# A change to a kernel

A Trainium2 kernel in raw Bass. Each change is traced through the code before it is run; then its result is given, and at the end why.

## The inputs

From the reference program:

~~~python
D_MODEL = 1024
BATCH = 1
SEQ = 512
DEPTH = 1
HEAD_DIM = 64
LRU_WIDTH = D_MODEL // 2
LRU_BLOCKS = 8
LRU_BLOCK_DIM = LRU_WIDTH // LRU_BLOCKS
CONV_WIDTH = 4
LRU_C = 8.0
NSA_HEADS = D_MODEL // 128
NSA_KV_HEADS = 2
NSA_GROUP = NSA_HEADS // NSA_KV_HEADS
NSA_WIDTH = NSA_HEADS * HEAD_DIM
NSA_KV_WIDTH = NSA_KV_HEADS * HEAD_DIM
CMP_LEN = 32
CMP_STRIDE = 16
SLC_LEN = 64
N_SELECT = 16
WINDOW = 512
SLC_Q_CHUNK = 32
FOX_HEADS = D_MODEL // 128
FOX_WIDTH = FOX_HEADS * HEAD_DIM
Q_BLOCK = 128
D_MIX = LRU_WIDTH + NSA_WIDTH + FOX_WIDTH
IN_SPLITS = (LRU_WIDTH, LRU_WIDTH,
             NSA_WIDTH, NSA_KV_WIDTH, NSA_KV_WIDTH, NSA_KV_WIDTH, NSA_KV_WIDTH, NSA_KV_WIDTH, NSA_KV_WIDTH,
             3 * NSA_HEADS, NSA_WIDTH,
             FOX_WIDTH, FOX_WIDTH, FOX_WIDTH, FOX_HEADS, FOX_WIDTH)
D_IN = sum(IN_SPLITS)
IN_OFFSETS = tuple(int(o) for o in np.cumsum(IN_SPLITS)[:-1])
NORM_EPS = 1e-6
NEG_INF = -1e30
FORCE_SCORE = 1e9
def setup_inputs(seed: int = 0) -> dict:
    key = jax.random.key(seed)
    ks = jax.random.split(key, 22)
    f32 = jnp.float32
    def nrm(k, shape, scale):
        return jax.random.normal(k, shape, f32) * scale
    L = DEPTH
    a0 = jax.random.uniform(ks[10], (L, LRU_WIDTH), f32, 0.9, 0.999)
    return {
        'x': nrm(ks[0], (BATCH, SEQ, D_MODEL), 1.0),
        'norm_g': 1.0 + nrm(ks[1], (L, D_MODEL), 0.1),
        'w_in': nrm(ks[2], (L, D_MODEL, D_IN), D_MODEL ** -0.5),
        'w_out': nrm(ks[3], (L, D_MIX, D_MODEL), D_MIX ** -0.5),
        'conv_w': nrm(ks[4], (L, CONV_WIDTH, LRU_WIDTH), CONV_WIDTH ** -0.5),
        'conv_b': nrm(ks[5], (L, LRU_WIDTH), 0.02),
        'lru_wa': nrm(ks[6], (L, LRU_BLOCKS, LRU_BLOCK_DIM, LRU_BLOCK_DIM), LRU_BLOCK_DIM ** -0.5),
        'lru_ba': nrm(ks[7], (L, LRU_WIDTH), 0.1),
        'lru_wx': nrm(ks[8], (L, LRU_BLOCKS, LRU_BLOCK_DIM, LRU_BLOCK_DIM), LRU_BLOCK_DIM ** -0.5),
        'lru_bx': nrm(ks[9], (L, LRU_WIDTH), 0.1),
        'lru_lambda': jnp.log(a0) - jnp.log1p(-a0),
        'nsa_q_g': 1.0 + nrm(ks[11], (L, HEAD_DIM), 0.1),
        'nsa_k_g': 1.0 + nrm(ks[12], (L, 3, HEAD_DIM), 0.1),
        'cmp_pe_k': nrm(ks[13], (L, CMP_LEN, HEAD_DIM), 0.1),
        'cmp_pe_v': nrm(ks[14], (L, CMP_LEN, HEAD_DIM), 0.1),
        'cmp_wk': nrm(ks[15], (L, CMP_LEN, HEAD_DIM, HEAD_DIM), (CMP_LEN * HEAD_DIM) ** -0.5),
        'cmp_wv': nrm(ks[16], (L, CMP_LEN, HEAD_DIM, HEAD_DIM), (CMP_LEN * HEAD_DIM) ** -0.5),
        'nsa_gate_b': nrm(ks[17], (L, 3 * NSA_HEADS), 0.1),
        'fox_q_g': 1.0 + nrm(ks[18], (L, HEAD_DIM), 0.1),
        'fox_k_g': 1.0 + nrm(ks[19], (L, HEAD_DIM), 0.1),
        'fox_f_b': 2.0 + nrm(ks[20], (L, FOX_HEADS), 0.5),
    }
def setup_inputs(seed=0):
    import zlib
    import numpy as np
    out = dict(_drawn_inputs(seed))
    spreads = {}
    factors = {'conv_b': 3.551,
     'lru_ba': 8.0,
     'lru_bx': 8.0,
     'nsa_q_g': 8.0,
     'nsa_k_g': 8.0,
     'cmp_pe_k': 8.0,
     'cmp_pe_v': 3.499,
     'nsa_gate_b': 8.0,
     'fox_q_g': 5.491,
     'fox_k_g': 5.369}
    for name, (base, spread) in spreads.items():
        noise = np.random.default_rng([zlib.crc32(name.encode()), seed]).standard_normal(out[name].shape)
        drawn = base * np.exp(spread * noise) if base else spread * noise
        out[name] = jnp.asarray(drawn.astype(out[name].dtype))
    for name, factor in factors.items():
        out[name] = (out[name] * factor).astype(out[name].dtype)
    return out
~~~

## The kernel

This version passes the check below. Parts that the changes do not touch are left out, as marked.

~~~python
from contextlib import ExitStack
import numpy as np
import concourse.bass as bass
from concourse import mybir
F32 = mybir.dt.float32
F32R = mybir.dt.float32r
BF16 = mybir.dt.bfloat16
ACT = mybir.ActivationFunctionType
ALU = mybir.AluOpType
AX = mybir.AxisListType
P = 128
SEQ, D = 512, 1024
HD = 64
KT = D // P
NT = SEQ // P
LRU_T = 512 // P
HEADS = 8
KVH = 2
GROUP = HEADS // KVH
CMP_LEN, CMP_STRIDE = 32, 16
N_CMP = (SEQ - CMP_LEN) // CMP_STRIDE + 1
CMP_PAD = 32
CONV = 4
D_MIX = 1536
ET = D_MIX // P
EPS = 1e-6
NEG = -1e30
CHUNKS = ([("u", j) for j in range(4)] + [("kc", 0), ("vc", 0), ("ks", 0), ("kw", 0)]
# ... lines 29 to 31 left out
N_IN = len(CHUNKS)
N_STREAM = N_IN + ET
AT = {x: c for c, x in enumerate(CHUNKS)}
NORMED = [c for c, (kind, _) in enumerate(CHUNKS) if kind in ("ks", "kw", "nq", "fq", "fk")]
TOKEN_MAJOR = {"vn": 3, "vf": 2}
FG_W = HEADS + 3 * HEADS
VN_W = 2 * KVH * HD + FG_W
VN_P = VN_W // TOKEN_MAJOR["vn"]
NSA_END = AT["zl", 3] + 1
FOX_END = AT["zn", 3] + 1
RAW, HL = 3, 4
AHEAD = 3
T_LAG, V_LAG = 5, 7
VISITS = {0: (0,), 3: tuple(range(1, NT))}
TILES = (1, 2, 0, 0, 3, 1, 2, 3)
S_RING, P_RING, M_RING, R_RING = 4, 6, 8, 4
KEYS = 3 * P
PT_W = (NT - 1) * KEYS + NT * P
MIDDLE = 3
COLS = {"u": 0, "zl": 512, "nq": 1024, "kc": 1536, "vc": 1664, "ks": 1792, "vs": 1920, "kw": 2048, "vw": 2176,
        "gl": 2304, "zn": 2328, "fq": 2840, "fk": 3352, "vf": 3864, "fl": 4376, "zf": 4384}
CH = {}
# ... lines 54 to 59 left out
CH_W = _at
IDENT, BLOCK, CAUSAL, CMPMASK, CONST_W = 0, P, 2 * P, 3 * P, 3 * P + NT * CMP_PAD
FIRST_Z = AT["zn", 0]
TAIL_AT = (AT["vc", 0], AT["vc", 0], AT["ks", 0], AT["ks", 0], AT["kw", 0], AT["nq", 0], AT["vn", 0], AT["vn", 0])
OUT_ORDER = (2, 1, 0, 3)
STACK_LAG = 6
POOL_SQUARES = (1, 3, 5)
VECTOR_SQUARES = tuple(k for k in range(KT) if k not in POOL_SQUARES)
GAIN = {"ks": "ks_g", "kw": "kw_g", "nq": "nq_g", "fq": "fq_g", "fk": "fk_g"}
def program(nc, xT, x_tok, w_in, w_out, chan, const, lru_w, cmp_w, out):
    ctx = ExitStack()
    with ctx:
        def sem(name):
            return ctx.enter_context(nc.semaphore(name))
        def sb(name, shape, dt=F32, where=ctx):
            return where.enter_context(nc.sbuf_tensor(name, shape, dt))
# ... lines 76 to 91 left out
        qr = sb("qr", [P, 2, SEQ])
# ... lines 93 to 126 left out
                    u_pad = sb("u_pad", [P, LRU_T, SEQ + CONV - 1], F32, w)
                    xc = sb("xc", [P, LRU_T, SEQ], F32, w)
                    tau = sb("tau", [P, LRU_T, SEQ], F32, w)
                    ig = sb("ig", [P, LRU_T, SEQ], F32, w)
# ... lines 131 to 149 left out
        bank = [ctx.enter_context(nc.psum_tensor(f"bank{i}", [P, SEQ], F32)) for i in range(8)]
        PROJ = (bank[6], bank[0], bank[1])
        AUX_A, AUX_B, MEAN = bank[2], bank[3], bank[4]
        NORM_W = bank[5]
        SCORE = (bank[4], bank[5], bank[6], bank[0])
        PT = (bank[7], bank[1])
        PTB = len(PT)
        OUT = (bank[2], bank[3])
# ... lines 158 to 169 left out
        lru_gates, lru_sig, lru_tau = sem("lru_gates"), sem("lru_sig"), sem("lru_tau")
# ... lines 171 to 173 left out
        lru_sqrt, lru_seed = sem("lru_sqrt"), sem("lru_seed")
        lru_ix, lru_ixs, lru_h = sem("lru_ix"), sem("lru_ixs"), sem("lru_h")
        fg_sum, fg_act, gates_ready = sem("fg_sum"), sem("fg_act"), sem("gates_ready")
# ... lines 177 to 183 left out
        normed, h_ready, l_ready, stacked = sem("normed"), sem("h_ready"), sem("l_ready"), sem("stacked")
        cmp_s, cmp_shift, cmp_exp, cmp_p = sem("cmp_s"), sem("cmp_shift"), sem("cmp_exp"), sem("cmp_p")
        cmp_pT, cmp_pT_sb, cmp_o, cmp_o_read = sem("cmp_pT"), sem("cmp_pT_sb"), sem("cmp_o"), sem("cmp_o_read")
        s_ready, max_ready, p_ready = sem("s_ready"), sem("max_ready"), sem("p_ready")
        rcp_ready, p_scaled = sem("rcp_ready"), sem("p_scaled")
# ... lines 189 to 193 left out
        def chain(eng, name):
            s, n = sem(name), [0]
            def link(ins):
                n[0] += 1
                ins.then_inc(s, 1)
                eng().wait_ge(s, n[0])
            return link
        def proj_units(c):
            return sum(1 if k not in TOKEN_MAJOR else NT if j % TOKEN_MAJOR[k] == 0 else 0 for k, j in CHUNKS[:c])
        def width(c):
            return KT * VN_P if c < N_IN and CHUNKS[c][0] == "vn" else D
        def proj_bank(unit):
            first = max(proj_units(c) for c in (0, NSA_END, FOX_END) if proj_units(c) <= unit)
            return PROJ[(unit - first) % len(PROJ)]
        def wait_bank(eng, unit):
            if unit >= len(PROJ):
                eng.wait_ge(proj_read, unit - len(PROJ) + 1)
        def nth_normed(c):
            return NORMED.index(c)
        def stack_copies(c):
            return sum(0 if CHUNKS[x][0] in ("nq", "fq") else 4 for x in NORMED[:c])
        def pool_square(k):
            return (sq, work, std)[POOL_SQUARES.index(k)][:, :]
        def half_of(s):
            return slice(s * HD, (s + 1) * HD)
        def key_planes(c, s):
            kind, j = CHUNKS[c]
            if kind == "fk":
                return kh_fox[:, 2 * j + s, :], kl_fox[:, 2 * j + s, :]
            k = s + (KVH if kind == "kw" else 0)
            return kh_nsa[:, k, :], kl_nsa[:, k, :]
        def operand_parts(c, s):
            kind, j = CHUNKS[c]
            own, other = half_of(s), half_of(1 - s)
            if kind in ("nq", "fq"):
                q = (q_nsa if kind == "nq" else q_fox)[:, 2 * j + s, :]
                return q[own, :], q[other, :]
            return tuple(plane[own, :] for plane in key_planes(c, s))
        def wait_slot(eng, c):
            k = c - HL
            if k >= N_IN:
                eng.wait_ge(w_used, k - N_IN + 1)
            elif k >= 0:
                eng.wait_ge(proj_done, proj_units(k + 1))
        pairs = [("nsa", i, b) for i in range(HEADS // 2) for b in (1, 2)] + [("fox", i, 0) for i in range(HEADS // 2)]
        PAIR_UNITS = 2 * NT
        NSA_UNITS, UNITS = HEADS * PAIR_UNITS, len(pairs) * PAIR_UNITS
        def unit(u):
            w, r = divmod(u, PAIR_UNITS)
            group, i, b = pairs[w]
            return group, 2 * i + r % 2, b, TILES[r]
        def scores_of(u):
            group, h, b, _ = unit(u)
            if group == "nsa":
                k = 2 * (b - 1) + h // GROUP
                return q_nsa[:, h, :], kh_nsa[:, k, :], kl_nsa[:, k, :]
            return q_fox[:, h, :], kh_fox[:, h, :], kl_fox[:, h, :]
        def values_of(w, side):
            group, i, b = pairs[w]
            h = 2 * i + side
            if group == "nsa":
                k = 2 * (b - 1) + h // GROUP
                return v_nsa[:, :, k * HD:(k + 1) * HD]
            return v_fox[:, :, h * HD:(h + 1) * HD]
        def out_of(w):
            group, i, _ = pairs[w]
            return i + (HEADS // 2 if group == "fox" else 0)
        def by_token(ap):
            return ap.rearrange("p (t q) -> p t q", t=NT)
        def older_outputs(i):
            return (2 * (i - 4), 2 * (i - 4) + 1)
        def split_outputs(e):
            order = [x for i in range(4, 8) for x in older_outputs(i) + ((LRU_T + i - 1,) if i > 4 else ())]
            return (order + [LRU_T + 7]).index(e) + 1
        def z_raw(i):
            return qr[:, i % 2, :] if i < 4 else probs[:, i - 4, :]
        def z_gated(i):
            return sq[:, :] if i < 4 else pT[:, (i - 4) // 2, i % 2, 0:SEQ]
        def output_tile(e):
            if e < LRU_T:
                return lambda y: y[:, e, :], y_lru[:, e, :]
            i = e - LRU_T
            return lambda y: y[:, e, :], o_nsa[:, i, :]
        def copied_by_act(u):
            return unit(u)[3] >= NT - 2
        def wait_pT(eng, u):
            if copied_by_act(u):
                eng.wait_ge(pT_act, sum(copied_by_act(x) for x in range(u + 1)))
            else:
                eng.wait_ge(pT_dve, sum(not copied_by_act(x) for x in range(u + 1)))
        def wait_pT_buffer(eng, u):
            w = u // PAIR_UNITS
            if w >= 2:
                eng.wait_ge(av_done, NT * (w - 1))
        def probs_of(u, a, b):
            slot = u % P_RING
            spare = {P_RING - 2: work, P_RING - 1: std}
            return spare[slot][:, a:b] if slot in spare else probs[:, slot, a:b]
        def pT_of(u):
            t = unit(u)[3]
            return pT[:, u // PAIR_UNITS % 2, u % 2, t * KEYS:t * KEYS + (t + 1) * P]
        def steps(first, last):
            return [(s, (lambda u: u if first <= u < last else None)) for s in range(first, last + V_LAG + PAIR_UNITS)]
        def values_step(first, last, s):
            w, r = divmod(s - V_LAG - PAIR_UNITS, PAIR_UNITS)
            return (w, VISITS[r]) if r in VISITS and first <= w * PAIR_UNITS < last else None
        block = ctx.enter_context(nc.Block())
        @block.sync
        def _(sp):
            def load_w(c):
                if c >= N_STREAM:
                    return
                if c >= RAW:
                    sp.wait_ge(wl_ready, c - RAW + 1)
                src = (w_in[c] if c < N_IN else w_out[c - N_IN])[:, 0:width(c)]
                sp.dma_start(raw[:, c % RAW, 0:width(c)], src).then_inc(raw_loaded[c % RAW], 16)
            def stack(c):
                n = nth_normed(c)
                sp.wait_ge(h_ready, 2 * n + 2)
                sp.wait_ge(l_ready, n + 1)
                for s in range(2):
                    own, other = half_of(s), half_of(1 - s)
                    for plane in key_planes(c, s):
                        sp.dma_start(plane[other, :].bitcast(F32), plane[own, :].bitcast(F32)).then_inc(stacked, 16)
            def pair_up(i):
                sp.wait_ge(proj_read, proj_units(AT["kc" if i == 0 else "vc", 0]) + 1)
                if i == 1:
                    sp.wait_ge(kv_pe_ready, 1)
                for g in range(KVH):
                    half = slice(g * HD, (g + 1) * HD)
                    sp.dma_start(kv_pair[0:HD, g, :], kv_cm[half, i, :]).then_inc(kv_shifted[i], 16)
                    sp.dma_start(kv_pair[HD:P, g, 0:SEQ - 1], kv_cm[half, i, 1:SEQ]).then_inc(kv_shifted[i], 16)
            for k in range(KT):
                sp.dma_start(x_raw[:, k, :], xT[:, k, :]).then_inc(x_loaded[k], 16)
                if k == 0:
                    sp.dma_start(chn[:, :], chan).then_inc(chan_loaded, 16)
                if k == KT // 2 - 1:
                    load_w(0)
            load_w(1)
            load_w(2)
            sp.dma_start(cst[:, :], const).then_inc(const_loaded, 16)
            sp.dma_start(cmp_w_sb[:, :, :, :], cmp_w).then_inc(cmp_w_loaded, 16)
            load_w(3)
            sp.wait_ge(xl_ready, KT)
            sp.wait_ge(x_sq, len(VECTOR_SQUARES))
            sp.wait_ge(x_sq_pool, len(POOL_SQUARES))
            sp.dma_start(lru_w_sb[:, :, :, :], lru_w).then_inc(lru_w_loaded, 16)
            for c in range(4, N_STREAM + 6):
                load_w(c)
                k = c - 5
                if 0 <= k < N_IN:
                    if CHUNKS[k][0] in ("kc", "vc"):
                        pair_up(0 if CHUNKS[k][0] == "kc" else 1)
                k = c - STACK_LAG
                if 0 <= k < N_IN and CHUNKS[k][0] in ("ks", "kw", "fk"):
                    stack(k)
                if c == N_IN + 4:
                    sp.wait_ge(proj_done, proj_units(N_IN))
                    sp.dma_start(x_res[:, :, :], x_tok).then_inc(res_loaded, 16)
            for n, t in enumerate(OUT_ORDER):
                for half in range(2):
                    cols = slice(half * 512, (half + 1) * 512)
                    sp.wait_ge(out_ready, 2 * n + half + 1)
                    sp.dma_start(out[t * P:(t + 1) * P, cols], y_out[:, t, cols]).then_inc(stored, 16)
            sp.wait_ge(stored, 16 * 2 * NT)
        @block.gpsimd
        def _(pool):
            nc.gpsimd.memset(ones, 1.0).then_inc(ones_ready, 1)
            nc.gpsimd.memset(eps1[:, :], EPS)
            nc.gpsimd.memset(half_eps[:, 0:1], -0.5 * EPS)
            nc.gpsimd.memset(half_eps[:, 1:2], -32 * EPS)
            nc.gpsimd.memset(eps64[:, :], 64 * EPS)
            nc.gpsimd.memset(one1[:, :], 1.0)
            nc.gpsimd.memset(c_parts[:, :], 0.0)
            nc.gpsimd.memset(k_cmp[:, :, :], 0.0)
            nc.gpsimd.memset(mask_row[:, 0:SEQ - P], 0.0)
            nc.gpsimd.memset(v_cmp[:, :, :], 0.0)
            nc.gpsimd.memset(v_blocks[:, :, :], 0.0).then_inc(small_consts, 1)
            for k in POOL_SQUARES:
                pool.wait_ge(x_loaded[k], 16)
                nc.gpsimd.tensor_tensor(pool_square(k), x_raw[:, k, :], x_raw[:, k, :], ALU.mult).then_inc(x_sq_pool, 1)
            def scale_probs(first, last):
                for u in range(first, last):
                    group, h, b, t = unit(u)
                    q, n = u // 2, (t + 1) * P
                    pool.wait_ge(rcp_ready, q + 1)
                    p = probs_of(u, 0, n)
                    gate = gates[:, t, HEADS + 3 * h + b:HEADS + 3 * h + b + 1] if group == "nsa" else one1[:, :]
                    nc.gpsimd.tensor_scalar(p, p, rcp[:, q % R_RING, u % 2:u % 2 + 1], gate,
                                            ALU.mult, ALU.mult).then_inc(p_scaled, 1)
            pool.wait_ge(small_consts, 1)
            for c in range(N_STREAM):
                if c == NSA_END + AHEAD:
                    pool.wait_ge(gates_ready, 1)
                    scale_probs(0, NSA_UNITS)
                if c == FOX_END + AHEAD:
                    scale_probs(NSA_UNITS, UNITS)
                j = c - AHEAD - 1
                if 0 <= j < LRU_T:
                    pool.wait_ge(lru_sig, 2 * j + 2)
                    nc.gpsimd.tensor_tensor(ig[:, j, :], ig[:, j, :], xc[:, j, :], ALU.mult).then_inc(lru_ix, 1)
                j = c - AHEAD - 1 - LRU_T
                if 0 <= j < LRU_T:
                    pool.wait_ge(lru_sqrt, j + 1)
                    pool.wait_ge(lru_ix, j + 1)
                    nc.gpsimd.tensor_tensor(ig[:, j, :], ig[:, j, :], u_pad[:, j, 0:SEQ],
                                            ALU.mult).then_inc(lru_ixs, 1)
        @block.scalar
        def _(act):
            link = chain(lambda: act, "act_chain")
            def split_ahead(c):
                if c + AHEAD != AT["vn", 2]:
                    split(c + AHEAD)
            def split(c):
                if c >= N_STREAM:
                    return
                act.wait_ge(raw_loaded[c % RAW], 16 * (c // RAW + 1))
                wait_slot(act, c)
                act.activation(wh[:, c % HL, 0:width(c)], raw[:, c % RAW, 0:width(c)], ACT.Copy).then_inc(wh_ready, 1)
            def ch(name, j=0):
                return chn[:, CH[name] + j:CH[name] + j + 1]
            def rsqrt_seed(x, scale, y, y2, w, rows=P):
                big = scale != 1.0
                link(act.activation(y, x, ACT.Ln, bias=(eps64 if big else eps1)[0:rows, :], scale=scale))
                link(act.activation(y, y, ACT.Exp, scale=-0.5))
                act.activation(y2, y, ACT.Square)
                return act.activation(w, x, ACT.Identity, bias=half_eps[0:rows, int(big):int(big) + 1],
                                      scale=-0.5 * scale)
            def before(c):
                kind, j = CHUNKS[c]
                if kind == "u":
                    act.wait_ge(proj_read, proj_units(c) + 1)
                    act.activation(xc[:, j, :], u_pad[:, j, 0:SEQ], ACT.Identity, bias=ch("conv_b", j),
                                   scale=ch("conv_w", j)).then_inc(conv_first, 1)
                if kind == "zl":
                    act.wait_ge(proj_read, proj_units(c) + 1)
                    if j >= 1:
                        act.wait_ge(zl_done, j)
                    act.activation(sq[:, :], y_lru[:, j, :], ACT.Sigmoid).then_inc(zl_sig, 1)
                if c in NORMED:
                    act.wait_ge(proj_read, proj_units(c) + 1)
                    n = nth_normed(c)
                    if n >= 1:
                        act.wait_ge(norm_mean, n)
                    act.activation(sq[:, :], qr[:, n % 2, :], ACT.Square).then_inc(sq_ready, 1)
            def after(c):
                kind, j = CHUNKS[c]
                if kind == "u":
                    if j == 0:
                        act.wait_ge(csp_ready, 1)
                    act.wait_ge(lru_gates, j + 1)
                    act.activation(tau[:, j, :], AUX_A[:, :], ACT.Sigmoid, bias=ch("ba", j)).then_inc(lru_sig, 1)
                    act.activation(ig[:, j, :], AUX_B[:, :], ACT.Sigmoid, bias=ch("bx", j)).then_inc(lru_sig, 1)
                    act.wait_ge(lru_sig, 2 * j + 2)
                    act.activation(tau[:, j, :], tau[:, j, :], ACT.Tanh,
                                   scale=csp[:, 0, j:j + 1]).then_inc(lru_tau, 1)
            def norm_seeds(c):
                kind = CHUNKS[c][0]
                if c in NORMED:
                    n = nth_normed(c)
                    act.wait_ge(norm_mean, n + 1)
                    eighth = kind in ("nq", "fq")
                    if n >= 1:
                        act.wait_ge(normed, n)
                    rsqrt_seed(MEAN[:, :], 64.0 if eighth else 1.0, std[:, :], work[:, :],
                               NORM_W[:, :]).then_inc(norm_seed, 1)
            def norm_high(c):
                kind, j = CHUNKS[c]
                if c in NORMED:
                    n = nth_normed(c)
                    act.wait_ge(normed, n + 1)
                    if kind == "fq" and j == 0:
                        act.wait_ge(s_ready, NSA_UNITS)
                    for s in range(2):
                        high, _ = operand_parts(c, s)
                        act.activation(high, qr[half_of(s), n % 2, :], ACT.Copy).then_inc(h_ready, 1)
            def read_tokens(c, first, last):
                kind, j = CHUNKS[c]
                if kind not in TOKEN_MAJOR or j % TOKEN_MAJOR[kind]:
                    return
                for t in range(first, last):
                    unit = proj_units(c) + t
                    if t == 0:
                        act.wait_ge(proj_read, unit)
                        act.wait_ge(rcol_ready, 1)
                    act.wait_ge(proj_done, unit + 1)
                    dst = v_nsa[:, t, :] if kind == "vn" else v_fox[:, t, j * P:(j + 2) * P]
                    act.activation(dst, proj_bank(unit)[:, 0:VN_W if kind == "vn" else 2 * P], ACT.Copy,
                                   scale=rstd_col[:, t:t + 1]).then_inc(proj_read, 1)
            def gate_exps():
                act.wait_ge(fg_sum, 1)
                act.activation(gates[:, :, HEADS:], fg[:, :, HEADS:], ACT.Exp, scale=-1.0).then_inc(fg_act, 1)
                act.activation(gates[:, :, 0:HEADS], fg[:, :, 0:HEADS], ACT.Abs).then_inc(fg_act, 1)
                act.wait_ge(fg_act, 2)
                link(act.activation(gates[:, :, 0:HEADS], gates[:, :, 0:HEADS], ACT.Exp, scale=-1.0))
                act.activation(gates[:, :, 0:HEADS], gates[:, :, 0:HEADS], ACT.Ln, bias=one1[:, :]).then_inc(fg_act, 1)
            def place_log():
                act.wait_ge(log_T, 1)
                act.wait_ge(sel_ready, 1)
                for t in range(NT):
                    act.activation(log_f[:, t * P:(t + 1) * P], PT[0][t * FG_W:t * FG_W + HEADS, 0:P],
                                   ACT.Copy).then_inc(log_placed, 1)
            def z_gate(c):
                i = c - FIRST_Z
                act.wait_ge(proj_read, proj_units(c) + 1)
                if 1 <= i < 4:
                    act.wait_ge(y_ready, i)
                if i == 4:
                    act.wait_ge(av_done, NT * len(pairs))
                act.activation(z_gated(i), z_raw(i), ACT.Sigmoid).then_inc(z_sig, 1)
            def older_high(i):
                for e in older_outputs(i):
                    dst, src = output_tile(e)
                    act.activation(dst(yh), src, ACT.Copy).then_inc(yh_ready, 1)
            def fox_high(i):
                act.wait_ge(y_ready, i + 1)
                act.activation(yh[:, LRU_T + i, :], z_raw(i), ACT.Copy).then_inc(yh_ready, 1)
            def unit_exp(u):
                t, q = unit(u)[3], u // 2
# ... lines 513 to 523 left out
            def attention(first, last):
                for s, inside in steps(first, last):
                    u = inside(s - T_LAG)
                    if u is not None and copied_by_act(u):
                        act.wait_ge(pT_ready, u + 1)
                        wait_pT_buffer(act, u)
                        act.activation(pT_of(u), PT[u % PTB][:, 0:(unit(u)[3] + 1) * P], ACT.Copy).then_inc(pT_act, 1)
                    if inside(s) is not None:
                        unit_exp(s)
# ... lines 533 to 539 left out
            for k in range(KT):
                act.wait_ge(x_loaded[k], 16)
                act.activation(xh[:, k, :], x_raw[:, k, :], ACT.Copy, scale=ch("norm_g", k)).then_inc(xh_ready, 1)
                if k == KT // 2:
                    split(0)
            split(1)
            act.wait_ge(x_sq_used, KT)
            act.activation(rstd_bc[:, :], MEAN[:, :], ACT.Sqrt, bias=eps1[:, :], scale=1.0 / D).then_inc(std_ready, 1)
            split(2)
            for c in range(NSA_END):
                if c == AT["zl", 0]:
                    gate_exps()
                if CHUNKS[c][0] == "zl":
                    t = CHUNKS[c][1]
                    p = qr[:, t % 2, 0:HEADS * CMP_PAD]
                    act.wait_ge(cmp_shift, t + 1)
                    act.activation(p, p, ACT.Exp).then_inc(cmp_exp, 1)
                if c >= 1:
                    norm_seeds(c - 1)
                split_ahead(c)
                before(c)
                if c + AHEAD == AT["vn", 1]:
                    split(AT["vn", 2])
                read_tokens(c, 0, MIDDLE)
                if c >= 1:
                    after(c - 1)
                    norm_high(c - 1)
                read_tokens(c, MIDDLE, NT)
                if c == AT["kc", 0]:
                    act.wait_ge(lru_tau, LRU_T)
                    act.wait_ge(conv_done, LRU_T)
                    for j in range(LRU_T):
                        act.activation(u_pad[:, j, 0:SEQ], tau[:, j, :], ACT.Sqrt, scale=4.0).then_inc(lru_sqrt, 1)
                    act.preload_act_table_set("natural_log_exp_and_others")
                    for j in range(LRU_T):
                        act.wait_ge(lru_ix, j + 1)
                        link(act.activation(xc[:, j, :], tau[:, j, :], ACT.Ln, bias=one1[:, :]))
                        act.activation(xc[:, j, :], xc[:, j, :], ACT.Exp, scale=-1.0).then_inc(lru_seed, 1)
                if c == AT["nq", 0]:
                    act.wait_ge(cmp_evac, 1)
                    act.activation(k_cmp_sq[:, :, :], k_cmp[:, :, :], ACT.Square).then_inc(cmp_sq, 1)
                if c == AT["nq", 2]:
                    act.wait_ge(cmp_mean, 1)
                    rsqrt_seed(AUX_A[0:HD, 0:KVH * CMP_PAD].rearrange("p (g n) -> p g n", g=KVH), 1.0,
                               k_cmp_y[:, :, :], k_cmp_sq[:, :, :], k_cmp_w[:, :, :], HD).then_inc(cmp_std, 1)
                if c == AT["nq", 3]:
                    act.wait_ge(k_cmp_n, 1)
                    for half in (slice(0, HD), slice(HD, P)):
                        act.activation(k_cmp_h[half], k_cmp[:, :, :], ACT.Copy).then_inc(k_cmp_hr, 1)
            act.preload_act_table_set("natural_log_exp_and_others")
            attention(0, NSA_UNITS)
            for c in range(NSA_END, FOX_END):
                norm_seeds(c - 1)
                split(c + AHEAD)
                before(c)
                read_tokens(c, 0, MIDDLE)
                norm_high(c - 1)
                read_tokens(c, MIDDLE, NT)
                if c == AT["fk", 1]:
                    place_log()
                if CHUNKS[c][0] == "zn":
                    z_gate(c)
            act.preload_act_table_set("natural_log_exp_and_others")
            attention(NSA_UNITS, UNITS)
            act.wait_ge(s_ready, UNITS)
            act.wait_ge(y_ready, 4)
            for c in range(FOX_END, N_IN):
                i = c - FIRST_Z
                older_high(i)
                split(c + AHEAD)
                z_gate(c)
                if i > 4:
                    fox_high(i - 1)
            fox_high(7)
            for e in range(ET):
                split(N_IN + e + AHEAD)
        @block.vector
        def _(dve):
            link = chain(lambda: dve, "dve_chain")
            def ch(name, j=0):
                return chn[:, CH[name] + j:CH[name] + j + 1]
            def evac(c):
# ... lines 622 to 632 left out
                elif kind in ("zn", "zf"):
                    i = c - FIRST_Z
                    dst = z_raw(i)
                    if i == 0:
                        dve.wait_ge(l_ready, len(NORMED))
                    elif 2 <= i < 4:
                        dve.wait_ge(y_ready, i - 1)
                    elif i == 4:
                        dve.wait_ge(pT_ready, UNITS)
                else:
                    n = nth_normed(c)
                    dst = qr[:, n % 2, :]
                    if n >= 2:
                        dve.wait_ge(l_ready, n - 1)
                dve.tensor_tensor(dst, proj_bank(unit)[:, :], rstd_bc[:, :], ALU.mult).then_inc(proj_read, 1)
            def before(c):
                kind, j = CHUNKS[c]
                if kind in TOKEN_MAJOR:
                    return
                evac(c)
                if kind == "u":
                    for k in range(1, CONV):
                        if k == 1:
                            dve.wait_ge(conv_first, j + 1)
                        ins = dve.scalar_tensor_tensor(xc[:, j, :], u_pad[:, j, k:k + SEQ],
                                                       ch("conv_w", k * LRU_T + j), xc[:, j, :], ALU.mult, ALU.add)
                        if k < CONV - 1:
                            link(ins)
                        else:
                            ins.then_inc(conv_done, 1)
            def split_low(c):
                if c >= N_STREAM:
                    return
                dve.wait_ge(wh_ready, c + 1)
                cols = slice(0, width(c))
                dve.tensor_tensor(wl[:, c % HL, cols], raw[:, c % RAW, cols], wh[:, c % HL, cols].bitcast(F32),
                                  ALU.subtract).then_inc(wl_ready, 1)
            def lru_output(j):
                dve.wait_ge(zl_sig, j + 1)
                dve.tensor_tensor(y_lru[:, j, :], y_lru[:, j, :], sq[:, :], ALU.mult).then_inc(zl_done, 1)
                dve.wait_ge(zl_done, j + 1)
                dve.wait_ge(lru_h, j + 1)
                link(dve.tensor_tensor(y_lru[:, j, :], y_lru[:, j, :], u_pad[:, j, 0:SEQ], ALU.mult))
            def after(c):
                kind, j = CHUNKS[c]
                if c in NORMED:
                    n = nth_normed(c)
                    dve.wait_ge(norm_seed, n + 1)
                    link(dve.tensor_tensor(work[:, :], work[:, :], NORM_W[:, :], ALU.mult))
                    link(dve.scalar_tensor_tensor(std[:, :], work[:, :], 1.5, std[:, :], ALU.add, ALU.mult))
                    dve.scalar_tensor_tensor(qr[:, n % 2, :], qr[:, n % 2, :], ch(GAIN[kind]), std[:, :], ALU.mult,
                                             ALU.mult).then_inc(normed, 1)
                    for s in range(2):
                        high, low = operand_parts(c, s)
                        dve.wait_ge(h_ready, 2 * n + s + 1)
                        ins = dve.tensor_tensor(low, qr[half_of(s), n % 2, :], high.bitcast(F32), ALU.subtract)
                    ins.then_inc(l_ready, 1)
            def gate_sums():
                dve.wait_ge(proj_read, proj_units(AT["vn", 2]))
                bias = chn[:, CH["fg_b"]:CH["fg_b"] + FG_W].unsqueeze(1).broadcast_to([P, NT, FG_W])
                dve.tensor_tensor(fg[:, :, :], fg, bias, ALU.add).then_inc(fg_sum, 1)
            def branch_gates():
                dve.wait_ge(fg_act, 1)
                link(dve.tensor_scalar(gates[:, :, HEADS:], gates[:, :, HEADS:], 1.0, None, ALU.add))
                dve.reciprocal(gates[:, :, HEADS:], gates[:, :, HEADS:]).then_inc(gates_ready, 1)
                dve.wait_ge(gates_ready, 1)
            def log_sigmoid():
                f = fg[:, :, 0:HEADS]
                dve.wait_ge(fg_act, 3)
                link(dve.tensor_scalar(f, f, 0.0, None, ALU.min))
                dve.tensor_tensor(gates[:, :, 0:HEADS], f, gates[:, :, 0:HEADS], ALU.subtract).then_inc(log_ready, 1)
            def forget_gates():
                one, b = std[96:96 + HEADS, :], work[0:HEADS, :]
                mid = std[0:HEADS, :].bitcast(BF16)[:, 0:SEQ]
                dve.wait_ge(normed, len(NORMED))
                dve.wait_ge(log_placed, NT)
                link(dve.memset(one, 1.0))
# ... lines 710 to 717 left out
            def lru_tail(j, half):
                t, h, g, d = tau[:, j, :], u_pad[:, j, 0:SEQ], ig[:, j, :], xc[:, j, :]
                if half == 0:
                    dve.wait_ge(lru_seed, j + 1)
                    dve.wait_ge(lru_ixs, j + 1)
                    link(dve.scalar_tensor_tensor(h, t, 1.0, d, ALU.add, ALU.mult))
                    link(dve.scalar_tensor_tensor(d, h, 2.0, d, ALU.subtract, ALU.mult))
                    return
                link(dve.scalar_tensor_tensor(t, t, 1.0, d, ALU.subtract, ALU.mult))
                link(dve.scalar_tensor_tensor(g, g, -1.0, d, ALU.mult, ALU.mult))
                dve.tensor_tensor_scan(h, t, g, 0.0, ALU.mult, ALU.add).then_inc(lru_h, 1)
            def pair_pe(i):
                dve.wait_ge(kv_shifted[i], 64)
                if i == 1:
                    dve.wait_ge(cmp_prod, 1)
                pairs = kv_pair[:, :, :].rearrange("p g (n j two) -> p g n j two", j=8, two=2)
                for part in range(2):
                    o = CH["pe_k" if i == 0 else "pe_v"] + 8 * part
                    for g in range(KVH):
                        pe_row = chn[:, o:o + 8].unsqueeze(1).broadcast_to([P, SEQ // 16, 8])
                        ins = dve.tensor_tensor(kv_pe[:, part, g, :, :], pairs[:, g, :, :, 0], pe_row, ALU.add)
                ins.then_inc(kv_pe_ready, 1)
            def cmp_out(i):
                dve.wait_ge(cmp_prod, i + 1)
                dve.wait_ge(small_consts, 1)
                src = (AUX_A if i == 0 else AUX_B)[0:HD, 0:KVH * CMP_PAD].rearrange("p (g n) -> p g n", g=KVH)
                dve.tensor_copy((k_cmp if i == 0 else v_cmp)[:, :, 0:N_CMP], src[:, :, 0:N_CMP]).then_inc(cmp_evac, 1)
            def cmp_norm():
                dve.wait_ge(cmp_std, 1)
                kc, ks, ky, kw = (x[:, :, :].rearrange("p g n -> p (g n)") for x in (k_cmp, k_cmp_sq, k_cmp_y, k_cmp_w))
                link(dve.tensor_tensor(ks, ks, kw, ALU.mult))
                link(dve.scalar_tensor_tensor(ky, ks, 1.5, ky, ALU.add, ALU.mult))
                dve.scalar_tensor_tensor(kc, kc, ch("kcmp_g")[0:HD], ky, ALU.mult, ALU.mult).then_inc(k_cmp_n, 1)
                dve.wait_ge(k_cmp_hr, 2)
                for half in (slice(0, HD), slice(HD, P)):
                    dve.tensor_tensor(k_cmp_l[half], k_cmp[:, :, :], k_cmp_h[0:HD].bitcast(F32),
                                      ALU.subtract).then_inc(k_cmp_ready, 1)
            def cmp_values():
                dve.wait_ge(v_cmp_T, 1)
                for g in range(KVH):
                    for r in range(GROUP):
                        dve.tensor_copy(v_blocks[32 * r:32 * r + 32, g, r * HD:(r + 1) * HD],
                                        AUX_B[0:CMP_PAD, g * HD:(g + 1) * HD]).then_inc(v_cmp_ready, 1)
            def cmp_probs(t):
# ... lines 762 to 787 left out
                dve.tensor_tensor(p3, p3, rc.unsqueeze(2).broadcast_to([P, HEADS, CMP_PAD]),
                                  ALU.mult).then_inc(cmp_p, 1)
            def cmp_transposed(t):
                dve.wait_ge(cmp_pT, t + 1)
                if t == 0:
                    dve.wait_ge(normed, 6)
                if t >= 1:
                    dve.wait_ge(cmp_o, t)
                dve.tensor_copy(std[:, 0:2 * P], PT[0][:, 0:2 * P]).then_inc(cmp_pT_sb, 1)
            def cmp_out_read(t):
                dve.wait_ge(cmp_o, t + 1)
                dve.tensor_copy(o_nsa[:, :, t * P:(t + 1) * P],
                                OUT[t % 2][:, :].rearrange("p (i q) -> p i q", i=HEADS // 2)).then_inc(cmp_o_read, 1)
            def z_times_o(c):
                i = c - FIRST_Z
                z = z_raw(i)
                dve.wait_ge(pair_done, i + 1)
                dve.wait_ge(z_sig, i + 1)
                link(dve.tensor_tensor(z, z, z_gated(i), ALU.mult))
                if i < 4:
                    dve.tensor_tensor(o_nsa[:, i, :], z, o_nsa[:, i, :], ALU.mult).then_inc(y_ready, 1)
                else:
                    dve.tensor_tensor(z, z, o_fox[:, i - 4, :], ALU.mult).then_inc(y_ready, 1)
            def older_low(i):
                for e in older_outputs(i):
                    dst, src = output_tile(e)
                    dve.wait_ge(yh_ready, split_outputs(e))
                    dve.tensor_tensor(dst(yl), src, dst(yh).bitcast(F32), ALU.subtract).then_inc(yl_ready, 1)
            def fox_low(i):
                dve.wait_ge(yh_ready, split_outputs(LRU_T + i))
                dve.tensor_tensor(yl[:, LRU_T + i, :], z_raw(i), yh[:, LRU_T + i, :].bitcast(F32),
                                  ALU.subtract).then_inc(yl_ready, 1)
            def finish_pair(w):
                group, i, b = pairs[w]
                if b == 1:
                    return
                dve.wait_ge(av_done, NT * (w + 1))
                o = OUT[out_of(w) % 2][:, :]
                if group == "nsa":
                    if i == 0:
                        dve.wait_ge(cmp_o_read, NT)
                    dve.tensor_tensor(o_nsa[:, i, :], o, o_nsa[:, i, :], ALU.add).then_inc(pair_done, 1)
                else:
                    dve.tensor_copy(o_fox[:, i, :], o).then_inc(pair_done, 1)
            def attention(first, last):
                for s, inside in steps(first, last):
# ... lines 834 to 839 left out
                    if inside(s) is not None:
                        n = (unit(s)[3] + 1) * P
                        dve.wait_ge(s_ready, s + 1)
                        if s >= M_RING:
                            dve.wait_ge(p_ready, s - M_RING + 1)
# ... lines 845 to 856 left out
                    if u is not None and u % 2:
                        q = u // 2
                        dve.wait_ge(p_ready, u + 1)
                        if q >= R_RING:
                            dve.wait_ge(p_scaled, 2 * (q - R_RING) + 2)
                        dve.reciprocal(rcp[:, q % R_RING, :], rsum[:, q % R_RING, :]).then_inc(rcp_ready, 1)
                    v = values_step(first, last, s - 1)
                    if v is not None and NT - 1 in v[1]:
                        finish_pair(v[0])
            for k in range(KT):
                dve.wait_ge(x_loaded[k], 16)
                if k in VECTOR_SQUARES:
                    i = VECTOR_SQUARES.index(k)
                    if i >= 2:
                        dve.wait_ge(x_sq_used, VECTOR_SQUARES[i - 2] + 1)
                    dve.tensor_tensor(qr[:, i % 2, :], x_raw[:, k, :], x_raw[:, k, :], ALU.mult).then_inc(x_sq, 1)
                if k == 0:
                    dve.wait_ge(chan_loaded, 16)
                dve.wait_ge(xh_ready, k + 1)
                dve.scalar_tensor_tensor(xl[:, k, :], x_raw[:, k, :], ch("norm_g", k), xh[:, k, :].bitcast(F32),
                                         ALU.mult, ALU.subtract).then_inc(xl_ready, 1)
                if k == KT // 2 + 1:
                    split_low(0)
# ... lines 880 to 889 left out
            link(dve.tensor_tensor(csp[:, 0, :], csp[:, 0, :], csp[:, 1, :], ALU.add))
            dve.tensor_scalar(csp[:, 0, :], csp[:, 0, :], 4.0, None, ALU.mult).then_inc(csp_ready, 1)
            dve.wait_ge(x_sq_used, KT)
            dve.tensor_copy(mask_row[:, SEQ - P:], cst[:, CAUSAL:CAUSAL + P])
# ... lines 894 to 941 left out
            attention(NSA_UNITS, UNITS)
            dve.wait_ge(s_ready, UNITS)
            for c in range(FOX_END, N_IN):
                i = c - FIRST_Z
# ... lines 946 to 964 left out
        def _(pe):
# ... lines 966 to 1003 left out
            def head_mean(c):
                n = nth_normed(c)
                pe.wait_ge(sq_ready, n + 1)
                if n >= 1:
                    pe.wait_ge(norm_seed, n)
                pe.matmul(MEAN[:, :], block_mean, sq[:, :], start=True, stop=True).then_inc(norm_mean, 1)
            def gates_of(j):
                pe.wait_ge(conv_done, j + 1)
                if j >= 1:
                    pe.wait_ge(lru_sig, 2 * j)
                if j == 0:
                    pe.wait_ge(lru_w_loaded, 16)
                pe.matmul(AUX_A[:, :], lru_w_sb[:, 0, j, :], xc[:, j, :], start=True, stop=True)
                pe.matmul(AUX_B[:, :], lru_w_sb[:, 1, j, :], xc[:, j, :], start=True, stop=True)\
                    .then_inc(lru_gates, 1)
            def compress(i):
                pe.wait_ge(kv_pe_ready, i + 1)
                pe.wait_ge(cmp_w_loaded, 16)
                dst = (AUX_A if i == 0 else AUX_B)[0:HD, 0:KVH * CMP_PAD].rearrange("p (g n) -> p g n", g=KVH)
                for j in range(CMP_LEN // 2):
                    part = j // 8
                    mm = pe.matmul(dst[:, :, 0:N_CMP], cmp_w_sb[:, i, j, :],
                                   kv_pe[:, part, :, part:part + N_CMP, j % 8],
                                   start=(j == 0), stop=(j == CMP_LEN // 2 - 1))
                mm.then_inc(cmp_prod, 1)
            def cmp_scores(t):
                if t == 0:
                    pe.wait_ge(k_cmp_ready, 2)
                    pe.wait_ge(l_ready, 6)
                    pe.wait_ge(stacked, 16 * stack_copies(6))
                    pe.wait_ge(normed, 6)
                if t >= 2:
                    pe.wait_ge(cmp_shift, t - 1)
# ... lines 1037 to 1041 left out
            def cmp_transpose(t):
                pe.wait_ge(cmp_p, t + 1)
                if t >= 1:
                    pe.wait_ge(cmp_pT_sb, t)
                for g in range(KVH):
                    mm = pe.transpose(PT[0][:, g * P:(g + 1) * P], qr[:, t % 2, g * P:(g + 1) * P], ident)
                mm.then_inc(cmp_pT, 1)
            def cmp_values(t):
                pe.wait_ge(cmp_pT_sb, t + 1)
                if t == 0:
                    pe.wait_ge(v_cmp_ready, KVH * GROUP)
                if t >= 2:
                    pe.wait_ge(cmp_o_read, t - 1)
                for i in range(HEADS // 2):
                    g, r = divmod(i, GROUP // 2)
                    mm = pe.matmul(OUT[t % 2][:, i * P:(i + 1) * P], v_blocks[:, g, r * P:(r + 1) * P],
                                   std[:, g * P:(g + 1) * P], start=True, stop=True)
                mm.then_inc(cmp_o, 1)
            def unit_scores(u):
# ... lines 1061 to 1067 left out
                if u in (2, NSA_UNITS + 2):
                    pe.wait_ge(proj_read, proj_units(NSA_END if u == 2 else FOX_END) - 1)
                if u in (3, NSA_UNITS + 3):
                    pe.wait_ge(proj_read, proj_units(NSA_END if u == 3 else FOX_END))
                dst, q = SCORE[u % S_RING], q[:, t * P:(t + 1) * P]
                if group == "fox":
                    pe.matmul(dst[:, 0:n], head_sel[:, h, :], c_parts[:, 0:n], start=True, stop=False)
                pe.matmul(dst[:, 0:n], q, kh[:, 0:n], start=(group == "nsa"), stop=False)
                pe.matmul(dst[:, 0:n], q, kl[:, 0:n], start=False, stop=True).then_inc(s_ready, 1)
            def unit_transpose(u):
                pe.wait_ge(p_scaled, u + 1)
                if u >= PTB:
                    wait_pT(pe, u - PTB)
                for j in range(unit(u)[3] + 1):
                    cols = slice(j * P, (j + 1) * P)
                    mm = pe.transpose(PT[u % PTB][:, cols], probs_of(u, j * P, (j + 1) * P), ident)
                mm.then_inc(pT_ready, 1)
# ... lines 1085 to 1126 left out
            for c in range(NSA_END):
# ... lines 1128 to 1130 left out
                if c == AT["vc", 0]:
                    pe.wait_ge(rstd_ready, 1)
                    pe.wait_ge(const_loaded, 16)
                    pe.wait_ge(lru_sig, 2 * LRU_T)
                    for t in range(NT):
                        mm = pe.transpose(AUX_B[:, t * P:(t + 1) * P], rstd_bc[:, t * P:(t + 1) * P], ident)
# ... lines 1137 to 1158 left out
            for c in range(NSA_END, FOX_END):
                if c == NSA_END + 2:
                    wait_pT(pe, NSA_UNITS - 1)
                if c > NSA_END:
                    project(c)
                if c == AT["fk", 0]:
                    wait_pT(pe, NSA_UNITS - 2)
                    pe.wait_ge(log_ready, 1)
                    pe.wait_ge(gates_ready, 1)
                    pe.transpose(PT[0][:, 0:P], gates[:, :, :].rearrange("p t c -> p (t c)"), ident).then_inc(log_T, 1)
            pe.wait_ge(l_ready, len(NORMED))
            pe.wait_ge(stacked, 16 * stack_copies(len(NORMED)))
            pe.wait_ge(normed, len(NORMED))
            pe.wait_ge(c_ready, 1)
            attention(NSA_UNITS, UNITS)
            for c in range(FOX_END, N_IN):
                if c == FOX_END + 2:
                    wait_pT(pe, UNITS - 1)
                if c > FOX_END:
                    project(c)
# ... lines 1179 to 1200 left out
def pack(x, norm_g, w_in, w_out, conv_w, conv_b, lru_wa, lru_ba, lru_wx, lru_bx, lru_lambda, nsa_q_g, nsa_k_g,
# ... lines 1202 to 1205 left out
    for c, (kind, j) in enumerate(CHUNKS):
# ... lines 1207 to 1215 left out
    def put(name, a):
        a = np.asarray(a)
        chan[0:a.shape[0], CH[name]:CH[name] + a.shape[1]] = a
# ... lines 1219 to 1225 left out
    put("fg_b", np.tile(np.concatenate([fox_f_b[0], nsa_gate_b[0]]), (P, 1)))
# ... lines 1227 to 1242 left out
def constants():
    c = np.zeros((P, CONST_W), np.float32)
    i = np.arange(P)
    c[:, IDENT:IDENT + P] = np.eye(P)
    c[:, BLOCK:BLOCK + P] = (i[:, None] // HD == i[None, :] // HD) / HD
    c[:, CAUSAL:CAUSAL + P] = np.where(i[None, :] > i[:, None], NEG, 0.0)
    n = np.arange(CMP_PAD)
    for t in range(NT):
        seen = (n[None, :] * CMP_STRIDE + CMP_LEN - 1 <= (t * P + i)[:, None]) & (n[None, :] < N_CMP)
        c[:, CMPMASK + t * CMP_PAD:CMPMASK + (t + 1) * CMP_PAD] = np.where(seen, 0.0, NEG)
    return c
def kernel(**inputs):
# ... lines 1255 to 1258 left out
    for name, a in pack(**{k: np.asarray(v) for k, v in inputs.items()}).items():
        a = np.ascontiguousarray(a)
        arrays[f"in_{name}"] = a
        args.append(nc.dram_tensor(f"in_{name}", a.shape, mybir.dt.from_np(a.dtype), kind="ExternalInput").ap())
    y = nc.dram_tensor("out_y", (SEQ, D), F32, kind="ExternalOutput").ap()
# ... lines 1264 to 1267 left out
~~~

## The check

Each version is built for the chip and then run in the instruction-level simulator with its race detector on. The run must end, and the outputs must be finite and agree with the reference within bounds. A version can fail by a data race, a semaphore race, a deadlock, NaN or inf, wrong values, a read of memory that it has not written, or a refusal by the build. The simulator fills memory that was never written with NaN and refuses most reads of bytes that still belong to an earlier tile.

## Change 1, to the kernel above

~~~diff
--- before.py
+++ after.py
@@ -381,23 +381,37 @@
                     gate = gates[:, t, HEADS + 3 * h + b:HEADS + 3 * h + b + 1] if group == "nsa" else one1[:, :]
                     nc.gpsimd.tensor_scalar(p, p, rcp[:, q % R_RING, u % 2:u % 2 + 1], gate,
                                             ALU.mult, ALU.mult).then_inc(p_scaled, 1)
+            def norm_high(c):
+                kind, j = CHUNKS[c]
+                n = nth_normed(c)
+                pool.wait_ge(normed, n + 1)
+                if kind == "fq" and j == 0:
+                    pool.wait_ge(s_ready, NSA_UNITS)
+                for s in range(2):
+                    high, _ = operand_parts(c, s)
+                    pool.wait_ge(lru_ixs, LRU_T)
+                    if c >= NORMED[6]:
+                        pool.wait_ge(p_scaled, NSA_UNITS)
+                    if 2 * n + s:
+                        pool.wait_ge(h_ready, 2 * n + s)
+                    nc.gpsimd.tensor_copy(high, qr[half_of(s), n % 2, :]).then_inc(h_ready, 1)
             pool.wait_ge(small_consts, 1)
-            for c in range(N_STREAM):
-                if c == NSA_END + AHEAD:
-                    pool.wait_ge(gates_ready, 1)
-                    scale_probs(0, NSA_UNITS)
-                if c == FOX_END + AHEAD:
-                    scale_probs(NSA_UNITS, UNITS)
-                j = c - AHEAD - 1
-                if 0 <= j < LRU_T:
-                    pool.wait_ge(lru_sig, 2 * j + 2)
-                    nc.gpsimd.tensor_tensor(ig[:, j, :], ig[:, j, :], xc[:, j, :], ALU.mult).then_inc(lru_ix, 1)
-                j = c - AHEAD - 1 - LRU_T
-                if 0 <= j < LRU_T:
-                    pool.wait_ge(lru_sqrt, j + 1)
-                    pool.wait_ge(lru_ix, j + 1)
-                    nc.gpsimd.tensor_tensor(ig[:, j, :], ig[:, j, :], u_pad[:, j, 0:SEQ],
-                                            ALU.mult).then_inc(lru_ixs, 1)
+            for j in range(LRU_T):
+                pool.wait_ge(lru_sig, 2 * j + 2)
+                nc.gpsimd.tensor_tensor(ig[:, j, :], ig[:, j, :], xc[:, j, :], ALU.mult).then_inc(lru_ix, 1)
+            for j in range(LRU_T):
+                pool.wait_ge(lru_sqrt, j + 1)
+                pool.wait_ge(lru_ix, j + 1)
+                nc.gpsimd.tensor_tensor(ig[:, j, :], ig[:, j, :], u_pad[:, j, 0:SEQ], ALU.mult).then_inc(lru_ixs, 1)
+            for c in NORMED[0:6]:
+                norm_high(c)
+            pool.wait_ge(gates_ready, 1)
+            pool.wait_ge(h_ready, 12)
+            scale_probs(0, NSA_UNITS)
+            for c in NORMED[6:]:
+                norm_high(c)
+            pool.wait_ge(h_ready, 2 * len(NORMED))
+            scale_probs(NSA_UNITS, UNITS)
         @block.scalar
         def _(act):
             link = chain(lambda: act, "act_chain")
@@ -457,16 +471,6 @@
                         act.wait_ge(normed, n)
                     rsqrt_seed(MEAN[:, :], 64.0 if eighth else 1.0, std[:, :], work[:, :],
                                NORM_W[:, :]).then_inc(norm_seed, 1)
-            def norm_high(c):
-                kind, j = CHUNKS[c]
-                if c in NORMED:
-                    n = nth_normed(c)
-                    act.wait_ge(normed, n + 1)
-                    if kind == "fq" and j == 0:
-                        act.wait_ge(s_ready, NSA_UNITS)
-                    for s in range(2):
-                        high, _ = operand_parts(c, s)
-                        act.activation(high, qr[half_of(s), n % 2, :], ACT.Copy).then_inc(h_ready, 1)
             def read_tokens(c, first, last):
                 kind, j = CHUNKS[c]
                 if kind not in TOKEN_MAJOR or j % TOKEN_MAJOR[kind]:
@@ -563,7 +567,6 @@
                 read_tokens(c, 0, MIDDLE)
                 if c >= 1:
                     after(c - 1)
-                    norm_high(c - 1)
                 read_tokens(c, MIDDLE, NT)
                 if c == AT["kc", 0]:
                     act.wait_ge(lru_tau, LRU_T)
@@ -593,7 +596,6 @@
                 split(c + AHEAD)
                 before(c)
                 read_tokens(c, 0, MIDDLE)
-                norm_high(c - 1)
                 read_tokens(c, MIDDLE, NT)
                 if c == AT["fk", 1]:
                     place_log()
~~~

### Trace

1. The diff, hunk by hunk.
 - Hunk 1 (Pool): adds a `norm_high` that reads `qr`, writes the high planes (`q_nsa`, `q_fox`, `kh_nsa`, `kh_fox`), increments `h_ready` and waits on `normed`, `s_ready`, `lru_ixs`, `p_scaled`, `h_ready`. It also unrolls the `for c in range(N_STREAM)` loop into phases.
 - Hunk 2 (Act): deletes its `norm_high`, with the waits on `normed` and `s_ready` and the `h_ready` increments.
 - Hunks 3 and 4 (Act): delete the two calls, in the NSA loop and in the fox loop.

2. Unrolled Pool order. In the old loop, `j = c - AHEAD - 1` gave `lru_ix` at c = 4..7, and `- LRU_T` gave `lru_ixs` at c = 8..11. `scale_probs(0, NSA_UNITS)` followed at NSA_END+3, and the fox scaling came last. The new order is four ix, four ixs, six highs, NSA scaling, eight highs, fox scaling. Within the old work the order is the same, and the waits on `lru_sig`, `lru_sqrt`, `lru_ix` and `gates_ready` are kept.

3. Which chunks are `NORMED[0:6]`? `CHUNKS` is partly left out. `cmp_scores` waits `l_ready, 6`, `normed, 6` and `stack_copies(6)`, which fits ks, kw and nq0..3. The remaining eight are fq0..3 and fk0..3, so 14 in all. `pool.wait_ge(h_ready, 12)` is two per chunk for six chunks, and `2 * len(NORMED)` is 28. Both counts are reachable.

4. `h_ready` values. For n=0, s=0 there is no self-wait and the value becomes 1. For n=0, s=1 the wait is `h_ready >= 1`, giving 2. For n=6, s=0 the wait is 12, giving 13. For n=13, s=1 the wait is 27, giving 28. The consumers are Vector `2 * n + s + 1` and sync `2 * n + 2`. Is there a second incrementer? The Act function and both its calls are gone, so only Pool increments, and each increment is ordered after the previous one. No wait can be met by a different mix.

5. Can Pool block before the first high? It waits `lru_ixs` at 4, which needs `lru_sig` at 8 and `lru_sqrt` at 4. Act does `after(3)` at c=4, giving `lru_sig` 8 and `lru_tau` 4, then issues the four Sqrt in that same iteration, `if c == AT["kc", 0]`. Act then waits `lru_ix`, and Pool issues all four ix before its first wait on `lru_sqrt`. None of this needs `h_ready`: ks is chunk 6, and Vector's first `h_ready` wait follows its `normed` increment. There is no cycle here.

6. Vector's `after(c)` increments `normed`, then waits `h_ready` per half, then increments `l_ready`. Pool needs only `normed, n + 1`. Act's `norm_seeds` needs `normed, n`, which does not depend on Pool's current copy. The chain runs seeds, normed, high, low, so there is no loop.

7. NSA scaling before fox highs: can it starve? `scale_probs(0, NSA_UNITS)` needs `gates_ready` and `rcp_ready`. The former comes from `gate_exps` at zl 0 through `branch_gates`; the six NSA highs precede it, and they depend on chunks that `cmp_scores` needs too. Vector's schedule around NSA attention is left out, but Act runs `attention(0, NSA_UNITS)` before any fox `norm_seeds`. `normed` 7 therefore already required the end of Act's NSA attention, whose last copy waits `pT_ready` (the last tile is 3, so `copied_by_act`), and PE's transposes wait `p_scaled`. By then Pool has finished its scaling. Pool's `p_scaled >= NSA_UNITS` and `s_ready >= NSA_UNITS` are both met.

8. Fox scaling now follows 14 highs. PE waits `l_ready, len(NORMED)` before fox attention anyway, so no fox probability is due before the highs exist.

9. Data ordering of the new read: `qr[half_of(s), n % 2, :]` is written by Vector's last gain product, which increments `normed`; Pool waits `n + 1`. Who overwrites that slot? `evac` for n+2 waits `l_ready, n - 1` in its own index, that is, the earlier occupant's lows are done. Vector issued those after its `h_ready` waits. `zn` 0 waits for all `l_ready`. In the zl phase the compression scores follow `l_ready, 6` at PE, so the in-place Exp on `qr` comes after the Pool reads. The read is closed on both sides.

10. Data ordering of the new write. Readers are Vector (`h_ready`), sync `stack` (`h_ready, 2 * n + 2`) and PE, through `l_ready` and `stacked`. Overwriting an operand still in use by NSA scores: `fq` 0 waits `s_ready, NSA_UNITS`, now on Pool. Could `q_fox` or `kh_fox` share bytes with something that Act's own order used to protect? The allocations are left out. What is visible is that fox `normed` follows Vector's LRU tail (`lru_seed`, `lru_ixs`) and all the NSA exps through `p_scaled`, so earlier Act work on LRU or probability buffers is ordered before Pool's write.

11. Waits lost by Act. Did later Act work lean on `normed, n + 1`? `norm_seeds` keeps `normed, n` before it overwrites `std`, `work` and bank 5. After n=5, `unit_exp` may write `work` and `std` as probability slots (body left out). Act waits `cmp_shift` at each zl chunk, and PE's `cmp_scores` waited `normed, 6` before producing those scores, so that order survives. `sq` is rewritten by zl 0 only after `norm_seeds(nq3)` waited `norm_mean, 6`.

12. Did later Act work lean on the lost `s_ready, NSA_UNITS`? The vf evacuation writes `v_fox`. Before it, Act has waited for `pT_ready` of the last NSA unit, which PE issues after that unit's scores; `proj_done` for vf is later still on PE. `place_log` waits `log_T` and `sel_ready`, both unchanged.

13. PSUM and banks: the new copy touches only SBUF, as Pool must; the Trainium skill's PSUM page forbids GpSimd any PSUM operand. `qr` is `sb("qr", ...)`, and the key planes are stacked by DMA, which cannot reach PSUM, so they are SBUF as well. `q_nsa` and `q_fox` are indexed as SBUF planes by partition halves.

14. Operand legality and rounding: source and destination both start at partition 0 or 64 with 64 rows and 512 columns, shapes equal. The destination is a rounded-float plane judging by `high.bitcast(F32)`, and a Pool copy to it is a converting copy like the Act Copy it replaces. Vector computes `low` from what was actually stored, so a different rounding of the high part would still be compensated. Were the copy not to round at all, `low` would be zero and precision would drop; the Trainium skill does not say how a Pool copy rounds to that type.

15. Consecutive Pool instructions: the Trainium skill's GPSIMD page warns that the eight cores are not ordered between instructions. The high copies read Vector's data, not a preceding Pool result. The explicit `h_ready`, `lru_ixs` and `p_scaled` waits fence Pool against its own earlier writes. After them, `pool.wait_ge(h_ready, 12)` and the wait for 28 fence the scaling.

16. Weighing. No cycle, count mismatch or unordered pair appears in the printed lines. The riskiest new access is Pool's write of the fox high planes, possibly over reused bytes; it is closed by `pool.wait_ge(s_ready, NSA_UNITS)` with `pool.wait_ge(p_scaled, NSA_UNITS)` and `normed`. What remains is the unseen aliasing and the rounding of the Pool copy. The forecast is that the version passes.

Verdict before the run: it passes the check (chance of passing: 86 in 100).

### Result

The version passed the check. It also gave the right result on a Trainium2 chip.

## Why change 1 passed

A near version failed with a data race:

~~~text
RaceCondition: Serialization hazard (Pool instruction with Q7 core 4 reading SBUF partitions 64-79 then Pool instruction with Q7 core 0 reading SBUF partitions 64-79): the earlier instruction is Pool instruction #27 and engine Pool is only synchronized with Pool instructions through #25 when the current instruction issues; two Q7 cores both reading, or both writing, the same 16 SBUF partitions at the same time can corrupt data and hang the Pool engine (seen on trn2 hardware). Make the Pool engine wait for the earlier instruction's completion before it issues the current one.
Earlier instruction:
[cut]
~~~

From that version to this one:

~~~diff
--- before.py
+++ after.py
@@ -390,4 +390,9 @@
                 for s in range(2):
                     high, _ = operand_parts(c, s)
+                    pool.wait_ge(lru_ixs, LRU_T)
+                    if c >= NORMED[6]:
+                        pool.wait_ge(p_scaled, NSA_UNITS)
+                    if 2 * n + s:
+                        pool.wait_ge(h_ready, 2 * n + s)
                     nc.gpsimd.tensor_copy(high, qr[half_of(s), n % 2, :]).then_inc(h_ready, 1)
             pool.wait_ge(small_consts, 1)
@@ -402,7 +407,9 @@
                 norm_high(c)
             pool.wait_ge(gates_ready, 1)
+            pool.wait_ge(h_ready, 12)
             scale_probs(0, NSA_UNITS)
             for c in NORMED[6:]:
                 norm_high(c)
+            pool.wait_ge(h_ready, 2 * len(NORMED))
             scale_probs(NSA_UNITS, UNITS)
         @block.scalar
~~~

The high planes move from Act to Pool, so Pool now runs copies whose operands start at partition 0 (`half_of(0)`) and at partition 64 (`half_of(1)`), next to its own full-height instructions. By the settled rule, a Pool instruction's cores are counted from its operand's start partition. A copy starting at partition 64 therefore has core 0 on partitions 64-79, while a full-height instruction has core 4 there.

The message names exactly that: core 4 reading 64-79, then core 0 reading 64-79, with Pool not synchronized with the earlier instruction. Its body is cut. Likely the earlier instruction is the last `lru_ixs` product and the later one a start-64 copy.

The passing version adds the waits at each change of start. `pool.wait_ge(lru_ixs, LRU_T)` separates the LRU products from the first copies. `pool.wait_ge(h_ready, 2 * n + s)` separates each copy from the one before it, though a start-0 copy and a start-64 copy of 64 rows have no partition in common. `pool.wait_ge(h_ready, 12)` and `pool.wait_ge(h_ready, 2 * len(NORMED))` separate copies from the following scaling. `pool.wait_ge(p_scaled, NSA_UNITS)` separates NSA scaling from the fox copies. The data waits on `normed` order Pool against Vector; they cover Pool's own earlier reads only as far as Vector had itself waited for them, and by the message that did not reach #27.

The trace in hindsight. The forecast was right. Step 15 decided it, listing the right fences, but only as order against Pool's "own earlier writes". The message is about two reads of partitions 64-79 by different cores, which no data dependence covers; the trace never saw that the start at partition 64 shifts the cores. Step 16 credits `s_ready`, `p_scaled` and `normed` for the riskiest access and passes over that.

The counts 12 and 6 agree with the printed waits, and 14 and 28 with the column widths in `COLS`. Steps 3, 7, 10 and 11 rested partly on left-out lines. The pass on simulator and chip settles the doubts on rounding in step 14 and on aliasing in step 10 as far as the outputs show.

To carry over. When work with operands starting at partition 64 moves onto Pool beside full-height Pool instructions, check that a completion wait separates any two instructions, neighbours or not, that put different cores on the same 16 partitions, even where both only read.
